# A change to a kernel

A Trainium2 kernel in Tile for eight cores. Each change is traced through the code before it is run; then its result is given, and at the end why.

## The inputs

From the reference program:

~~~python
D_MODEL = 1024
BATCH = 1
SEQ = 512
DEPTH = 2
D_FF = 2816
N_EVEN = (DEPTH + 1) // 2
N_ODD = DEPTH // 2
S5_WIDTH = D_MODEL // 2
S5_GROUP = 16
S5_GROUPS = S5_WIDTH // S5_GROUP
S5_STATE = 64
GLA_HEADS = 4
GLA_DK = D_MODEL // 4 // GLA_HEADS
GLA_DV = D_MODEL // 2 // GLA_HEADS
GLA_RANK = 16
GLA_GATE_NORM = 16.0
RET_HEADS = 8
RET_DK = D_MODEL // RET_HEADS
RET_DV = 2 * D_MODEL // RET_HEADS
ROPE_BASE = 10000.0
CHUNK = 64
EPS = 1e-6
AB_IN = S5_WIDTH + 2 * GLA_HEADS * GLA_DK + 2 * GLA_HEADS * GLA_DV + 2 * GLA_RANK
AB_OUT = S5_WIDTH + GLA_HEADS * GLA_DV
RET_IN = 2 * RET_HEADS * RET_DK + 2 * RET_HEADS * RET_DV
RET_OUT = RET_HEADS * RET_DV
kernel_name = 'hybrid_s5_gla_retention_macaron_encoder'
_first_inputs = setup_float32
_narrow_inputs = setup_float32
~~~

The reference program's inputs, by name, type and shape, before any split over the cores:

~~~text
x: bfloat16 [1, 512, 1024]
ffn1_norm: bfloat16 [2, 1024]
ffn1_w1: bfloat16 [2, 1024, 5632]
ffn1_w2: bfloat16 [2, 2816, 1024]
mix_norm: bfloat16 [2, 1024]
ffn2_norm: bfloat16 [2, 1024]
ffn2_w1: bfloat16 [2, 1024, 5632]
ffn2_w2: bfloat16 [2, 2816, 1024]
ab_w_in: bfloat16 [1, 1024, 2080]
s5_lambda_re: bfloat16 [1, 2, 32, 64]
s5_lambda_im: bfloat16 [1, 2, 32, 64]
s5_b_re: bfloat16 [1, 2, 32, 64, 16]
s5_b_im: bfloat16 [1, 2, 32, 64, 16]
s5_c_re: bfloat16 [1, 2, 32, 16, 64]
s5_c_im: bfloat16 [1, 2, 32, 16, 64]
s5_log_dt: bfloat16 [1, 2, 32]
s5_d: bfloat16 [1, 512]
s5_w_glu: bfloat16 [1, 512, 512]
gla_w_gk: bfloat16 [1, 2, 16, 256]
gla_b_gk: bfloat16 [1, 2, 256]
gla_norm: bfloat16 [1, 512]
ab_w_out: bfloat16 [1, 1024, 1024]
ret_w_in: bfloat16 [1, 1024, 6144]
ret_norm: bfloat16 [1, 2048]
ret_w_out: bfloat16 [1, 2048, 1024]
final_norm: bfloat16 [1024]
~~~

## The kernel

This version passes the check below. Parts that the changes do not touch are left out, as marked.

~~~python
import math
import numpy as np
import ml_dtypes
from concourse import mybir
import concourse.bass as bass
BF = mybir.dt.bfloat16
F32 = mybir.dt.float32
I32 = mybir.dt.int32
ACT = mybir.ActivationFunctionType
OP = mybir.AluOpType
GROUPS = [list(range(8))]
EPS = 1e-6
MAGIC = 12582912.0
TWO_PI = 6.283185
DFF = 352
_dbg = None
def input_shard_spec():
    return {}
def _tables():
    bf = lambda a: np.ascontiguousarray(a.astype(ml_dtypes.bfloat16))
    f32 = lambda a: np.ascontiguousarray(a.astype(np.float32))
    t = {}
    t["ident"] = bf(np.eye(128))
    zin = np.zeros((64, 4, 240))
    for g in range(4):
        for p in range(16):
            zin[16 * g + p, g, 112 + p] = 1
    t["zin"] = bf(zin.reshape(64, 960))
    zout = np.zeros((128, 8, 112))
    for s in range(8):
        for p in range(16):
            zout[16 * s + p, s, 48 + p] = 1
    t["zout"] = bf(zout.reshape(128, 896))
    j = np.arange(128)[:, None]
# ... lines 35 to 40 left out
    kk = np.tile(np.concatenate([np.arange(9), 8 * np.arange(64)])[None], (128, 1))
# ... lines 42 to 57 left out
def kernel(tc, ins, outs):
    nc = tc.nc
    pid = nc.partition_id()
    V, S, T = nc.vector, nc.scalar, nc.tensor
    tabs = {k: nc.inline_tensor(v, name="tab_" + k) for k, v in _tables().items()}
    out = outs[0]
    with tc.sbuf_pool(name="cst", bufs=1) as cst, tc.sbuf_pool(name="wk", bufs=2) as wk, \
            tc.sbuf_pool(name="one", bufs=1) as one, \
            tc.psum_pool(name="pmm", bufs=5) as pmm, tc.psum_pool(name="psm", bufs=3) as psm:
        def P(shape, dt=F32):
            return pmm.tile(shape, dt, name="mm")
        def Q(shape, dt=F32):
            return psm.tile(shape, dt, name="sm")
        def ld(dst, src, eng=None):
            (eng or nc.sync).dma_start(out=dst, in_=src)
        xin = cst.tile([64, 1024], BF, name="xin")
        for hf in range(2):
            ld(xin[hf * 32:(hf + 1) * 32, :], ins["x"][0, bass.ds(pid * 32 + hf * 256, 32), :])
        ident = cst.tile([128, 128], BF, name="ident")
        ld(ident[:], tabs["ident"][:, :], nc.scalar)
        grow = cst.tile([56, 128], BF, name="grow")
        for n, (nm, off) in enumerate((("ffn1_norm", 0), ("mix_norm", 16), ("ffn2_norm", 32))):
            ld(grow[off:off + 16, :], ins[nm][:, :].rearrange("l (c p) -> (l c) p", p=128), nc.scalar)
        ld(grow[48:56, :], ins["final_norm"][:].rearrange("(c p) -> c p", p=128), nc.scalar)
        def load_ffn(i, w1, w2, l):
            a = cst.tile([128, 8, 704], BF, name="w1_%d" % i, tag="w1", bufs=2)
            b = cst.tile([128, 3, 1024], BF, name="w2_%d" % i, tag="w2", bufs=2)
            for h in range(2):
                ld(a[:, :, h * DFF:(h + 1) * DFF],
                   w1[l, :, bass.ds(pid * DFF + h * 2816, DFF)].rearrange("(k p) f -> p k f", p=128))
            ld(b[:, 0:2, :], w2[l, bass.ds(pid * DFF, 256), :].rearrange("(k p) f -> p k f", p=128))
            ld(b[0:96, 2, :], w2[l, bass.ds(pid * DFF + 256, 96), :])
            return a, b
        ffw = [load_ffn(0, ins["ffn1_w1"], ins["ffn1_w2"], 0)]
        lam = []
        for nm in ("s5_lambda_re", "s5_lambda_im"):
            r = cst.tile([128, 2, 2], BF, name=nm)
            for d in range(2):
                ld(r[:, d], ins[nm][0, d, bass.ds(pid * 4, 4), :].rearrange("(gp q) n -> (q n) gp", q=2), nc.scalar)
            lam.append(r)
        ldt = cst.tile([128, 2, 2], BF, name="ldt")
        for q in range(2):
            for d in range(2):
                ld(ldt[q * 64:(q + 1) * 64, d],
                   ins["s5_log_dt"][0, d, bass.ds(pid * 4, 4)].rearrange("(gp q) -> q gp", q=2)[q].partition_broadcast(64),
                   nc.scalar)
        bmat = []
        for nm in ("s5_b_re", "s5_b_im"):
            r = cst.tile([128, 2, 2, 16], BF, name=nm)
            for d in range(2):
                ld(r[:, d], ins[nm][0, d, bass.ds(pid * 4, 4), :, :].rearrange("(gp q) n p -> (q n) gp p", q=2), nc.scalar)
            bmat.append(r)
        cmat = []
        for nm in ("s5_c_re", "s5_c_im"):
            r = cst.tile([16, 2, 4, 64], BF, name=nm)
            for d in range(2):
                ld(r[:, d], ins[nm][0, d, bass.ds(pid * 4, 4), :, :].rearrange("g p n -> p g n"), nc.scalar)
            cmat.append(r)
        dsk = cst.tile([16, 4], BF, name="dsk")
        ld(dsk[:], ins["s5_d"][0, bass.ds(pid * 64, 64)].rearrange("(g p) -> p g", p=16), nc.scalar)
        def const(nm, shape, dt):
            r = cst.tile(shape, dt, name="c_" + nm)
            ld(r[:], tabs[nm][:, :].rearrange("p (a b) -> p a b", a=shape[1]) if len(shape) == 3 else tabs[nm][:, :])
            return r
        kk = const("kk", [128, 73], F32)
        zin = const("zin", [64, 4, 240], BF)
        zout = const("zout", [128, 8, 112], BF)
        masks = const("masks", [128, 2, 128], BF)
        scan0 = const("scan0", [128, 512], F32)
        h0 = pid // 2
        win = ins["ab_w_in"]
        wa = cst.tile([128, 8, 544], BF, name="wa")
        def wa_ld(c0, n, off):
            ld(wa[:, :, c0:c0 + n], win[0, :, bass.ds(off, n)].rearrange("(k p) f -> p k f", p=128))
        for rep in range(2):
            wa_ld(rep * 64, 64, h0 * 64 + 512)
            wa_ld(128 + rep * 64, 64, h0 * 64 + 768)
        wa_ld(256, 64, pid * 64)
        wa_ld(320, 32, 2048)
        wa_ld(352, 64, pid * 64 + 1024)
        wa_ld(416, 64, h0 * 256 - pid * 64 + 1088)
        wa_ld(480, 64, pid * 64 + 1536)
        wgk = cst.tile([128, 128], BF, name="wgk")
        nc.gpsimd.memset(wgk[:], 0.0)
        bgk = cst.tile([128, 1], BF, name="bgk")
        for d in range(2):
            ld(wgk[64 + 16 * d:80 + 16 * d, d * 64:(d + 1) * 64], ins["gla_w_gk"][0, d, :, bass.ds(h0 * 64, 64)], nc.scalar)
            ld(bgk[d * 64:(d + 1) * 64, :], ins["gla_b_gk"][0, d, bass.ds(h0 * 64, 64)].unsqueeze(1), nc.scalar)
        gnr = cst.tile([64, 1], BF, name="gnr")
        ld(gnr[:], ins["gla_norm"][0, bass.ds(pid * 64, 64)].unsqueeze(1), nc.scalar)
        wglu = cst.tile([128, 8, 512], BF, name="wglu", tag="bigB")
        ld(wglu[64:128], ins["s5_w_glu"][0].rearrange("(r p) f -> p r f", p=64))
        wab = cst.tile([128, 8, 1024], BF, name="wab", tag="bigA")
        ld(wab[0:64], ins["ab_w_out"][0, 512:1024, :].rearrange("(r p) f -> p r f", p=64))
        ld(wab[64:128], ins["ab_w_out"][0, 0:512, :].rearrange("(r p) f -> p r f", p=64))
        ffw.append(load_ffn(1, ins["ffn2_w1"], ins["ffn2_w2"], 0))
        ffw.append(load_ffn(2, ins["ffn1_w1"], ins["ffn1_w2"], 1))
        wr = cst.tile([128, 8, 768], BF, name="wr", tag="bigA")
        for c0, n, off in ((0, 128, pid * 128), (128, 128, pid * 128 + 1024), (256, 256, pid * 256 + 2048),
                           (512, 256, pid * 256 + 4096)):
            ld(wr[:, :, c0:c0 + n], ins["ret_w_in"][0, :, bass.ds(off, n)].rearrange("(k p) f -> p k f", p=128))
        cosT = const("cos", [128, 512], F32)
        sinT = const("sin", [128, 512], F32)
        dec = cst.tile([128, 4, 512], BF, name="dec")
        ld(dec[:], tabs["decay"][bass.ds(pid * 128, 128), :].rearrange("p (a b) -> p a b", a=4))
        wro = cst.tile([128, 2, 1024], BF, name="wro", tag="bigB")
        ld(wro[:], ins["ret_w_out"][0, bass.ds(pid * 256, 256), :].rearrange("(k p) f -> p k f", p=128))
        rnr = cst.tile([128, 2], BF, name="rnr")
        ld(rnr[:], ins["ret_norm"][0, bass.ds(pid * 256, 256)].rearrange("(k p) -> p k", p=128), nc.scalar)
        ffw.append(load_ffn(3, ins["ffn2_w1"], ins["ffn2_w2"], 1))
        ones = cst.tile([128, 128], BF, name="ones")
        V.memset(ones[:], 1.0 / 1024)
        xT = cst.tile([128, 2, 8, 32], F32, name="xT")
# ... lines 171 to 173 left out
        for hf in range(2):
# ... lines 175 to 177 left out
        gain = cst.tile([128, 56], F32, name="gain")
        V.tensor_copy(gain[:], gps[:])
        def rsqrt(src, n, scale, tag):
            m = wk.tile([128, n], F32, name="rq_m" + tag)
            y = wk.tile([128, n], F32, name="rq_y" + tag)
            t = wk.tile([128, n], F32, name="rq_t" + tag)
            V.tensor_scalar(m[:], src, scale, EPS, OP.mult, OP.add)
            V.tensor_scalar(y[:].bitcast(I32), m[:].bitcast(I32), 1, None, OP.logical_shift_right)
            V.tensor_scalar(y[:].bitcast(I32), y[:].bitcast(I32), -1.0, 1597463007.0, OP.mult, OP.add)
            for a, b in ((-0.5, 1.5), (-0.5, 1.5), (-0.5, 1.5)):
                V.tensor_tensor(t[:], y[:], y[:], OP.mult)
                V.scalar_tensor_tensor(t[:], t[:], a, m[:], OP.mult, OP.mult)
                V.scalar_tensor_tensor(y[:], t[:], b, y[:], OP.add, OP.mult)
            return y
        def norm(hf, gi):
            sq = wk.tile([128, 256], BF, name="sq")
            xv = xT[:, hf].rearrange("p c t -> p (c t)")
            S.activation(sq[:], xv, ACT.Square)
            ms = Q([128, 32])
            for c in range(8):
                T.matmul(ms[:], ones[:], sq[:, c * 32:(c + 1) * 32], start=c == 0, stop=c == 7)
            xg = wk.tile([128, 8, 32], F32, name="xg")
            V.tensor_tensor(xg[:], xT[:, hf], gain[:, gi * 8:gi * 8 + 8].unsqueeze(2).to_broadcast([128, 8, 32]), OP.mult)
            r = rsqrt(ms[:], 32, 1.0, "n")
            h = wk.tile([128, 8, 32], BF, name="hn%d" % hf, bufs=1)
            V.tensor_tensor(h[:], xg[:], r[:].unsqueeze(1).to_broadcast([128, 8, 32]), OP.mult)
            return h
        def bcast(dst, src, **kw):
            with tc.collective(replica_groups=GROUPS, shared_outs=[dst], sems=1) as cc:
                (r,) = cc.sems
                inc = cc.remote_dma_broadcast_einops(dst, src, remote_sem=r, **kw)
                cc.wait_inc(r, inc, acquire=[dst])
        def gather(hf, gi):
            h = norm(hf, gi)
            ev = wk.tile([128, 8, 8, 32], BF, name="ev%d" % hf, bufs=1)
            bcast(ev[:], h[:], repeat="R p c t -> S p c R t")
            return ev
        def scatter(hf, part, scale):
            ss = wk.tile([128, 256], BF, name="ss%d" % hf, bufs=1)
            with tc.collective(replica_groups=GROUPS, shared_outs=[ss[:]], shared_ins=[part[:]], sems=1) as cc:
                (r,) = cc.sems
                inc = cc.remote_dma_broadcast_einops(ss[:], part[:], remote_sem=r, reduce="R p S f -> S p f", op=OP.add)
                cc.wait_inc(r, inc, acquire=[ss[:]], acquire_for_writing=[part[:]])
            xv = xT[:, hf].rearrange("p c t -> p (c t)")
            V.scalar_tensor_tensor(xv, ss[:], scale, xv, OP.mult, OP.add)
        def project_out(hf, w, kts, rhs, scale):
            part = wk.tile([128, 8, 8, 32], BF, name="part%d" % hf, bufs=1)
            for mp in range(4):
                ps = P([128, 2, 256])
                for u in range(2):
                    m = mp * 2 + u
                    for kt, kn in enumerate(kts):
                        T.matmul(ps[:, u, :], w[0:kn, kt, m * 128:(m + 1) * 128], rhs[0:kn, kt, :],
                                 start=kt == 0, stop=kt == len(kts) - 1)
                dst = part[:, :, mp * 2:mp * 2 + 2, :].rearrange("p s m t -> p m s t")
                src = ps[:].rearrange("p m (s t) -> p m s t", s=8)
                for u in range(2):
                    if (mp + u) % 2:
                        S.activation(dst[:, u], src[:, u], ACT.Copy)
                    else:
                        V.tensor_copy(dst[:, u], src[:, u])
            scatter(hf, part[:].rearrange("p s m t -> p s (m t)"), scale)
        def ffn(hf, ev, w):
            w1, w2 = w
            hid = wk.tile([128, 3, 256], BF, name="hid%d" % hf, bufs=1)
            for mt, mn in enumerate((128, 128, 96)):
                ps = P([128, 2, 256])
                for u in range(2):
                    for c in range(8):
                        T.matmul(ps[0:mn, u, :], w1[:, c, u * DFF + mt * 128:u * DFF + mt * 128 + mn],
                                 ev[:, c, :, :], start=c == 0, stop=c == 7)
                sg = wk.tile([128, 256], F32, name="sg")
                S.activation(sg[0:mn], ps[0:mn, 0, :], ACT.Silu)
                V.tensor_tensor(hid[0:mn, mt, :], sg[0:mn], ps[0:mn, 1, :], OP.mult)
            project_out(hf, w2, (128, 128, 96), hid, 0.5)
        def ffn_block(evs, i):
            for hf in range(2):
                ffn(hf, evs[hf], ffw[i])
        def s5_prepare():
            pt = {}
            f = lambda nm, shape, dt=F32: one.tile(shape, dt, name="s5_" + nm)
            dt_ = f("dt", [128, 4])
            fl = lambda t: t[:].rearrange("p a b -> p (a b)")
            S.activation(dt_[:], fl(ldt), ACT.Exp)
            lr = f("lr", [128, 4])
            V.tensor_scalar(lr[:], fl(lam[0]), -1e-4, None, OP.min)
            li = f("li", [128, 4])
            V.tensor_copy(li[:], fl(lam[1]))
            zr = f("zr", [128, 4])
            V.tensor_tensor(zr[:], lr[:], dt_[:], OP.mult)
            zi = f("zi", [128, 4])
            V.tensor_tensor(zi[:], li[:], dt_[:], OP.mult)
            def frac(dst, src, n):
                rr = one.tile(list(src.shape), F32, name="s5_fr%d" % n, tag="s5_fr%d" % min(n, 1))
                V.tensor_scalar(rr[:], src, MAGIC, MAGIC, OP.add, OP.subtract)
                V.tensor_tensor(dst, src, rr[:], OP.subtract)
            u0 = f("u0", [128, 4])
            V.tensor_scalar(u0[:], zi[:], 1.0 / (2 * math.pi), None, OP.mult)
# ... lines 276 to 334 left out
            wv = one.tile([128, 4, 2, 8, 16], BF, name="s5_wv", tag="s5_wv")
# ... lines 336 to 349 left out
            WV = f("WV", [128, 4, 2, 128], BF)
# ... lines 351 to 363 left out
            CA = f("CA", [128, 4, 2, 9, 16], BF)
# ... lines 365 to 410 left out
            TG = f("TG", [128, 4, 128], BF)
# ... lines 412 to 416 left out
            SN = f("SN", [128, 2, 4, 64])
# ... lines 418 to 429 left out
        def s5_core(pt, us, snd):
            up = P([128, 4, 64])
            for g in range(4):
                for s in range(8):
                    T.matmul(up[:, g, :], zin[:, g, 112 - 16 * s:240 - 16 * s],
                             us[:].rearrange("p (c s) -> p s c", s=8)[:, s, :], start=s == 0, stop=s == 7)
            U = one.tile([128, 4, 64], BF, name="U")
            S.activation(U[:], up[:], ACT.Copy)
            vp = P([128, 2, 4, 64])
            for dg in range(4):
                d, gp = divmod(dg, 2)
                for q in range(2):
                    for g2 in range(2):
                        g = gp * 2 + g2
                        rhs = U[:, g, :] if d == 0 else U[:, g, ::-1]
                        T.matmul(vp[g2 * 64:g2 * 64 + 64, q, dg, :], pt["WV"][:, dg, q, g2 * 64:g2 * 64 + 64], rhs,
                                 start=True, stop=True)
            f = lambda nm, shape, dt=F32: one.tile(shape, dt, name="s5c_" + nm)
            a = one.tile([128, 2, 4, 64], F32, name="s5c_a", tag="s5_wv")
            b = f("b", [128, 2, 4, 64])
            cb = pt["C"].unsqueeze(1).to_broadcast([128, 2, 4, 64])
            for q in range(2):
                V.tensor_tensor(a[:, q], vp[:, q], pt["C"], OP.mult)
                V.tensor_tensor(b[:, q], vp[:, 1 - q], pt["SN"][:, q], OP.mult)
            V.tensor_tensor(a[:], a[:], b[:], OP.add)
            z = f("z", [128, 2, 4, 64])
            fl = lambda t: t[:].rearrange("p a b c -> p (a b c)")
            V.tensor_tensor_scan(fl(z), fl(pt["rho"]), fl(a), 0.0, OP.mult, OP.add)
            for q in range(2):
                V.tensor_tensor(a[:, q], z[:, q], pt["C"], OP.mult)
                V.tensor_tensor(b[:, q], z[:, 1 - q], pt["SN"][:, q], OP.mult)
            xs = pt["xs"]
            for q in range(2):
                V.tensor_tensor(xs[:, q, :, 1:65], a[:, q], b[:, q], OP.subtract)
            yps = []
            Y = one.tile([128, 4, 64], BF, name="Y")
            for g2 in range(2):
                rows = slice(g2 * 64, g2 * 64 + 64)
                yp = P([128, 2, 64])
                for gp in range(2):
                    g = gp * 2 + g2
                    T.matmul(yp[:, gp, :], pt["TG"][:, g, :], U[:, g, :], start=True, stop=False)
                    for d in range(2):
                        dg = d * 2 + gp
                        k0 = 1 if d == 0 else 0
                        for q in range(2):
                            rhs = xs[rows, q, dg, 0:64] if d == 0 else xs[rows, q, dg, 63::-1]
                            T.matmul(yp[:, gp, :], pt["CA"][rows, dg, q, k0:k0 + 8, :].rearrange("p k q -> p (k q)"), rhs,
                                     start=False, stop=d == 1 and q == 1)
                V.tensor_copy(Y[:].rearrange("p (gp g2) c -> p g2 gp c", g2=2)[:, g2], yp[:])
            yt = P([128, 512])
            for s in range(8):
                for g in range(4):
                    T.matmul(yt[64:128, :].rearrange("p (c s) -> p s c", s=8)[:, s, :], zout[:, s, 48 - 16 * g:112 - 16 * g],
                             Y[:, g, :], start=g == 0, stop=g == 3)
            for hf in range(2):
                S.activation(snd[64:128, :, hf, :], yt[64:128, hf * 256:(hf + 1) * 256].rearrange("p (s t) -> p s t", s=8),
                             ACT.Gelu_apprx_tanh)
        def mixer_ab(evs, pt):
            q_ps, k_ps, t_ps = P([128, 512]), P([128, 512]), P([128, 512])
            for hf in range(2):
                for ps, c0, n in ((t_ps, 256, 96), (q_ps, 0, 128), (k_ps, 128, 128)):
                    for c in range(8):
                        T.matmul(ps[0:n, hf * 256:(hf + 1) * 256], wa[:, c, c0:c0 + n], evs[hf][:, c, :, :],
                                 start=c == 0, stop=c == 7)
            us = one.tile([64, 512], BF, name="us")
            S.activation(us[:], t_ps[0:64, :], ACT.Copy)
            glo = one.tile([128, 512], BF, name="glo")
            V.tensor_copy(glo[64:96, :], t_ps[64:96, :])
            q_sb = one.tile([128, 512], F32, name="q_sb", tag="q_sb")
            V.tensor_copy(q_sb[:], q_ps[:])
            k_sb = one.tile([128, 512], F32, name="k_sb", tag="k_sb")
            S.activation(k_sb[:], k_ps[:], ACT.Copy)
            z_ps = P([128, 512])
            T.matmul(z_ps[:], wgk[64:96, :], glo[64:96, :], start=True, stop=True)
            nbg = one.tile([128, 1], F32, name="nbg")
            V.tensor_scalar(nbg[:], bgk[:], -1.0, None, OP.mult)
            sp = one.tile([128, 512], F32, name="sp", tag="sp")
            S.activation(sp[:], z_ps[:], ACT.Softplus, bias=nbg[:], scale=-1.0)
            v_sb = one.tile([128, 4, 128], BF, name="v_sb")
            sog = one.tile([128, 4, 64], F32, name="sog")
            ogs = one.tile([128, 4, 64], F32, name="ogs")
            for tp in range(2):
                ps = P([128, 2, 192])
                for u in range(2):
                    for c in range(8):
                        T.matmul(ps[:, u, :], evs[tp][:, c, u * 4:u * 4 + 4, :].rearrange("p r t -> p (r t)"), wa[:, c, 352:544],
                                 start=c == 0, stop=c == 7)
                V.tensor_copy(v_sb[:, tp * 2:tp * 2 + 2, :], ps[:, :, 0:128])
# ... lines 519 to 521 left out
            Pc = one.tile([128, 512], F32, name="Pc", tag="Pc")
            V.tensor_tensor_scan(Pc[0:64, :], scan0[0:64, :], sp[0:64, :], 0.0, OP.mult, OP.add)
            V.tensor_tensor_scan(Pc[64:128, ::-1], scan0[64:128, ::-1], sp[64:128, ::-1], 0.0, OP.mult, OP.add)
            E = one.tile([128, 3, 512], F32, name="E")
            S.activation(E[:, 0, :], Pc[:], ACT.Exp, scale=-1.0 / 16)
            S.activation(E[:, 1, :], Pc[:], ACT.Exp, scale=1.0 / 16)
            dc = one.tile([128, 8], F32, name="dc")
            S.activation(dc[0:64, :], Pc[0:64, 63::64], ACT.Exp, scale=-1.0 / 16)
            S.activation(dc[64:128, :], Pc[64:128, 0::64], ACT.Exp, scale=-1.0 / 16)
            PL = one.tile([128, 512], F32, name="PL", tag="sp")
# ... lines 532 to 536 left out
            qd = one.tile([128, 512], BF, name="qd")
            ki = one.tile([128, 512], BF, name="ki")
            kd = one.tile([128, 512], BF, name="kd")
# ... lines 540 to 545 left out
            kdt = one.tile([128, 4, 128], BF, name="kdt")
            S.activation(kdt[:], kt_ps[:], ACT.Copy)
            sf_ps, sb_ps = P([128, 4, 128]), P([128, 4, 128])
            for tt in range(4):
                cs_ = slice(tt * 128, (tt + 1) * 128)
                T.matmul(sf_ps[:, tt, :], ki[0:64, cs_], qd[0:64, cs_], start=True, stop=True)
                T.matmul(sb_ps[:, tt, :], ki[64:128, cs_], qd[64:128, cs_], start=True, stop=True)
            smf = one.tile([128, 4, 128], BF, name="smf")
            smb = one.tile([128, 4, 128], BF, name="smb")
            V.tensor_tensor(smf[:], sf_ps[:], masks[:, 0, :].unsqueeze(1).to_broadcast([128, 4, 128]), OP.mult)
            V.tensor_tensor(smb[:], sb_ps[:], masks[:, 1, :].unsqueeze(1).to_broadcast([128, 4, 128]), OP.mult)
            kvp = [P([128, 4, 128]) for _ in range(2)]
            for c in range(8):
                r0 = 64 * (c % 2)
                T.matmul(kvp[c % 2][:, c // 2, :], kdt[r0:r0 + 64, c // 2, :], v_sb[r0:r0 + 64, c // 2, :], start=True, stop=True)
            st = one.tile([128, 8, 128], F32, name="st", tag="st")
            sb = one.tile([128, 8, 128], BF, name="stb")
            V.memset(sb[0:64, 0, :], 0.0)
            V.memset(sb[64:128, 7, :], 0.0)
            for n in range(7):
                for rows, c, c1 in ((slice(0, 64), n, n + 1), (slice(64, 128), 7 - n, 6 - n)):
                    kv = kvp[c % 2][rows, c // 2, :]
                    if n == 0:
                        V.tensor_copy(st[rows, c1, :], kv)
                    else:
                        V.scalar_tensor_tensor(st[rows, c1, :], st[rows, c, :], dc[rows, c:c + 1], kv, OP.mult, OP.add)
                    S.activation(sb[rows, c1, :], st[rows, c1, :], ACT.Copy)
            o_ps = P([128, 4, 128])
# ... lines 574 to 580 left out
            ss = one.tile([128, 4], F32, name="gss")
            junk = one.tile([128, 128], F32, name="junk")
# ... lines 583 to 585 left out
            gg = one.tile([128, 4, 64], BF, name="gg")
# ... lines 587 to 591 left out
            snd = one.tile([128, 8, 2, 32], BF, name="snd")
            gnf = one.tile([64, 1], F32, name="gnf")
            V.tensor_copy(gnf[:], gnr[:])
            for hf in range(2):
                V.tensor_scalar(snd[0:64, :, hf, :],
                                gt_ps[:, hf * 2:hf * 2 + 2, :].rearrange("p a (s t) -> p (a s) t", t=32),
                                gnf[:], None, OP.mult)
            s5_core(pt, us, snd)
            rcv = one.tile([128, 8, 64], BF, name="rcv")
            bcast(rcv[:], snd[:].rearrange("p s h t -> p s (h t)"), rearrange="R p S f -> S p R f")
            gl_ps = P([128, 8, 64])
            for rp in range(8):
                for r in range(8):
                    T.matmul(gl_ps[64:128, rp, :], wglu[64:128, r, rp * 64:(rp + 1) * 64], rcv[64:128, r, :],
                             start=r == 0, stop=r == 7)
            th = one.tile([128, 8, 64], F32, name="gth", tag="sp")
            S.activation(th[64:128], gl_ps[64:128], ACT.Tanh, scale=0.5)
            rc2 = one.tile([128, 8, 64], BF, name="rc2")
            V.scalar_tensor_tensor(rc2[64:128], th[64:128], 1.0, rcv[64:128], OP.add, OP.mult)
            V.tensor_copy(rc2[0:64], rcv[0:64])
            xo = P([128, 8, 64])
            for m in range(8):
                for r in range(8):
                    T.matmul(xo[:, m, :], wab[:, r, m * 128:(m + 1) * 128], rc2[:, r, :], start=r == 0, stop=r == 7)
            for hf in range(2):
                V.scalar_tensor_tensor(xT[:, hf], xo[:, :, hf * 32:(hf + 1) * 32], 0.5, xT[:, hf], OP.mult, OP.add)
        def mixer_ret(evs):
            qk = one.tile([128, 2, 512], BF, name="qkr", tag="Pc")
            v_sb = one.tile([128, 4, 256], BF, name="rv", tag="q_sb")
            sog = one.tile([128, 4, 256], BF, name="rsog", tag="k_sb")
            for hf in range(2):
                cs_ = slice(hf * 256, (hf + 1) * 256)
                ps = P([128, 2, 256])
                for u in range(2):
                    for c in range(8):
                        T.matmul(ps[:, u, :], wr[:, c, u * 128:(u + 1) * 128], evs[hf][:, c, :, :],
                                 start=c == 0, stop=c == 7)
                a = wk.tile([128, 2, 256], F32, name="rota", bufs=1)
                b = wk.tile([128, 2, 256], F32, name="rotb", bufs=1)
                bc = lambda t, r: t[r, cs_].unsqueeze(1).to_broadcast([r.stop - r.start, 2, 256])
                V.tensor_tensor(a[:], ps[:], bc(cosT, slice(0, 128)), OP.mult)
                lo, hi = slice(0, 64), slice(64, 128)
                V.tensor_tensor(b[lo], ps[hi], bc(sinT, hi), OP.mult)
                V.tensor_tensor(b[hi], ps[lo], bc(sinT, lo), OP.mult)
                V.tensor_tensor(qk[:, :, cs_], a[:], b[:], OP.add)
                for u in range(2):
                    tt = hf * 2 + u
                    pv = P([128, 512])
                    for c in range(8):
                        T.matmul(pv[:], evs[hf][:, c, u * 4:u * 4 + 4, :].rearrange("p r t -> p (r t)"), wr[:, c, 256:768],
                                 start=c == 0, stop=c == 7)
                    V.tensor_copy(v_sb[:, tt, :], pv[:, 0:256])
                    S.activation(sog[:, tt, :], pv[:, 256:512], ACT.Silu)
            stb = one.tile([128, 4, 512], BF, name="rst", tag="st")
            for jt in range(4):
                sps = P([128, 512])
                T.matmul(sps[:], qk[:, 1, jt * 128:(jt + 1) * 128], qk[:, 0, :], start=True, stop=True)
                V.tensor_tensor(stb[:, jt, :], sps[:], dec[:, jt, :], OP.mult)
            rn = one.tile([128, 2], F32, name="rn")
            V.tensor_copy(rn[:], rnr[:])
            for hf in range(2):
                ops = P([128, 2, 256])
                ss = wk.tile([128, 2], F32, name="rss")
                junk = wk.tile([128, 256], F32, name="rjunk", bufs=1)
                for u in range(2):
                    it = hf * 2 + u
                    for jt in range(4):
                        T.matmul(ops[:, u, :], stb[:, jt, it * 128:(it + 1) * 128], v_sb[:, jt, :], start=jt == 0, stop=jt == 3)
                    S.activation(junk[:], ops[:, u, :], ACT.Square, accum_out=ss[:, u:u + 1])
                r2 = rsqrt(ss[:], 2, 1.0 / 256, "r")
                gg = wk.tile([128, 2, 256], BF, name="rgg", bufs=1)
                tps = P([128, 2, 256], BF)
                for u in range(2):
                    V.scalar_tensor_tensor(gg[:, u, :], ops[:, u, :], r2[:, u:u + 1], sog[:, hf * 2 + u, :], OP.mult, OP.mult)
                    for vt in range(2):
                        T.transpose(tps[:, vt, u * 128:(u + 1) * 128], gg[:, u, vt * 128:(vt + 1) * 128], ident[:])
                oT = wk.tile([128, 2, 256], BF, name="roT", bufs=1)
                for vt in range(2):
                    V.tensor_scalar(oT[:, vt, :], tps[:, vt, :], rn[:, vt:vt + 1], None, OP.mult)
                project_out(hf, wro, (128, 128), oT, 1.0)
        dbg = (lambda i: _dbg("x%d" % i, xT[:].rearrange("p h c t -> p h (c t)"))) if _dbg else (lambda i: None)
        evs = [gather(hf, 0) for hf in range(2)]
        pt = s5_prepare()
        ffn_block(evs, 0)
        dbg(0)
        evs = [gather(hf, 2) for hf in range(2)]
        mixer_ab(evs, pt)
        dbg(1)
        evs = [gather(hf, 4) for hf in range(2)]
        ffn_block(evs, 1)
        dbg(2)
        evs = [gather(hf, 1) for hf in range(2)]
        ffn_block(evs, 2)
        dbg(3)
        evs = [gather(hf, 3) for hf in range(2)]
        mixer_ret(evs)
        dbg(4)
        evs = [gather(hf, 5) for hf in range(2)]
        ffn_block(evs, 3)
        dbg(5)
        for hf in range(2):
            h = norm(hf, 6)
# ... lines 694 to 696 left out
            fs = wk.tile([32, 1024], BF, name="fs", bufs=1)
            V.tensor_copy(fs[:], fp[:])
            fin = wk.tile([32, 8, 1024], BF, name="fin", bufs=1)
            bcast(fin[:], fs[:], repeat="R p f -> S p R f")
            nc.sync.dma_start(out=out[0, hf * 256:(hf + 1) * 256, :].rearrange("(r p) d -> p r d", p=32), in_=fin[:])
~~~

## The check

Each version is built for the chip and then run in the instruction-level simulator with its race detector on. The run must end, and the outputs must be finite and agree with the reference within bounds. A version can fail by a data race, a semaphore race, a deadlock, NaN or inf, wrong values, a read of memory that it has not written, or a refusal by the build. The simulator fills memory that was never written with NaN and refuses most reads of bytes that still belong to an earlier tile. Tile gives a tile its slot at its first write; tiles of one tag take their slots in the order in which the code first writes them, while other ready work may be reordered; a deadlock over slots is found when the kernel is built.

## Change 1, to the kernel above

~~~diff
--- before.py
+++ after.py
@@ -13,6 +13,7 @@
 MAGIC = 12582912.0
 TWO_PI = 6.283185
 DFF = 352
+PUMP = 360
 _dbg = None
 def input_shard_spec():
     return {}
@@ -79,92 +80,120 @@
         for n, (nm, off) in enumerate((("ffn1_norm", 0), ("mix_norm", 16), ("ffn2_norm", 32))):
             ld(grow[off:off + 16, :], ins[nm][:, :].rearrange("l (c p) -> (l c) p", p=128), nc.scalar)
         ld(grow[48:56, :], ins["final_norm"][:].rearrange("(c p) -> c p", p=128), nc.scalar)
-        def load_ffn(i, w1, w2, l):
-            a = cst.tile([128, 8, 704], BF, name="w1_%d" % i, tag="w1", bufs=2)
-            b = cst.tile([128, 3, 1024], BF, name="w2_%d" % i, tag="w2", bufs=2)
-            for h in range(2):
-                ld(a[:, :, h * DFF:(h + 1) * DFF],
-                   w1[l, :, bass.ds(pid * DFF + h * 2816, DFF)].rearrange("(k p) f -> p k f", p=128))
-            ld(b[:, 0:2, :], w2[l, bass.ds(pid * DFF, 256), :].rearrange("(k p) f -> p k f", p=128))
-            ld(b[0:96, 2, :], w2[l, bass.ds(pid * DFF + 256, 96), :])
+        pieces = []
+        def later(dst, src):
+            n = 2
+            for d in dst.shape:
+                n *= d
+            pieces.append((dst, src, n))
+        def pump(kb, gate=None):
+            left = kb * 1024
+            while pieces and left > 0:
+                dst, src, n = pieces.pop(0)
+                dma = nc.sync.dma_start(out=dst, in_=src)
+                if gate is not None:
+                    tc.add_manual_dep(dma.ins, gate.ins.name,
+                                      mybir.DependencyInfo(mybir.DependencyClass.Sync, mybir.DependencyReason.DATA),
+                                      reason="pace loads")
+                left -= n
+        def need(*tiles):
+            names = {t.tensor.name if hasattr(t, "tensor") else t[:].tensor.name for t in tiles}
+            while any(p[0].tensor.name in names for p in pieces):
+                pump(1)
+        def tile_ffn(i):
+            return (cst.tile([128, 8, 704], BF, name="w1_%d" % i, tag="w1", bufs=2),
+                    cst.tile([128, 3, 1024], BF, name="w2_%d" % i, tag="w2", bufs=2))
+        def load_ffn(i, w1, w2, l, step=4):
+            a, b = tile_ffn(i)
+            for k in range(0, 8, step):
+                for h in range(2):
+                    later(a[:, k:k + step, h * DFF:(h + 1) * DFF],
+                          w1[l, k * 128:(k + step) * 128, bass.ds(pid * DFF + h * 2816, DFF)].rearrange("(k p) f -> p k f", p=128))
+            for k in range(2):
+                later(b[:, k, :], w2[l, bass.ds(pid * DFF + k * 128, 128), :])
+            later(b[0:96, 2, :], w2[l, bass.ds(pid * DFF + 256, 96), :])
             return a, b
-        ffw = [load_ffn(0, ins["ffn1_w1"], ins["ffn1_w2"], 0)]
+        ffw = [load_ffn(0, ins["ffn1_w1"], ins["ffn1_w2"], 0, 8)]
+        pump(1 << 20)
+        def const(nm, shape, dt):
+            r = cst.tile(shape, dt, name="c_" + nm)
+            later(r[:], tabs[nm][:, :].rearrange("p (a b) -> p a b", a=shape[1]) if len(shape) == 3 else tabs[nm][:, :])
+            return r
+        h0 = pid // 2
+        win = ins["ab_w_in"]
+        wa = cst.tile([128, 8, 544], BF, name="wa")
+        def wa_ld(c0, n, off):
+            later(wa[:, :, c0:c0 + n], win[0, :, bass.ds(off, n)].rearrange("(k p) f -> p k f", p=128))
+        wa_ld(0, 64, h0 * 64 + 512)
+        wa_ld(128, 64, h0 * 64 + 768)
+        wa_ld(256, 64, pid * 64)
+        wa_ld(320, 32, 2048)
+        wa_ld(352, 64, pid * 64 + 1024)
+        wa_ld(416, 64, h0 * 256 - pid * 64 + 1088)
+        wa_ld(480, 64, pid * 64 + 1536)
         lam = []
         for nm in ("s5_lambda_re", "s5_lambda_im"):
             r = cst.tile([128, 2, 2], BF, name=nm)
             for d in range(2):
-                ld(r[:, d], ins[nm][0, d, bass.ds(pid * 4, 4), :].rearrange("(gp q) n -> (q n) gp", q=2), nc.scalar)
+                later(r[:, d], ins[nm][0, d, bass.ds(pid * 4, 4), :].rearrange("(gp q) n -> (q n) gp", q=2))
             lam.append(r)
         ldt = cst.tile([128, 2, 2], BF, name="ldt")
         for q in range(2):
             for d in range(2):
-                ld(ldt[q * 64:(q + 1) * 64, d],
-                   ins["s5_log_dt"][0, d, bass.ds(pid * 4, 4)].rearrange("(gp q) -> q gp", q=2)[q].partition_broadcast(64),
-                   nc.scalar)
+                later(ldt[q * 64:(q + 1) * 64, d],
+                      ins["s5_log_dt"][0, d, bass.ds(pid * 4, 4)].rearrange("(gp q) -> q gp", q=2)[q].partition_broadcast(64))
+        kk = const("kk", [128, 73], F32)
         bmat = []
         for nm in ("s5_b_re", "s5_b_im"):
             r = cst.tile([128, 2, 2, 16], BF, name=nm)
             for d in range(2):
-                ld(r[:, d], ins[nm][0, d, bass.ds(pid * 4, 4), :, :].rearrange("(gp q) n p -> (q n) gp p", q=2), nc.scalar)
+                later(r[:, d], ins[nm][0, d, bass.ds(pid * 4, 4), :, :].rearrange("(gp q) n p -> (q n) gp p", q=2))
             bmat.append(r)
         cmat = []
         for nm in ("s5_c_re", "s5_c_im"):
             r = cst.tile([16, 2, 4, 64], BF, name=nm)
             for d in range(2):
-                ld(r[:, d], ins[nm][0, d, bass.ds(pid * 4, 4), :, :].rearrange("g p n -> p g n"), nc.scalar)
+                later(r[:, d], ins[nm][0, d, bass.ds(pid * 4, 4), :, :].rearrange("g p n -> p g n"))
             cmat.append(r)
         dsk = cst.tile([16, 4], BF, name="dsk")
-        ld(dsk[:], ins["s5_d"][0, bass.ds(pid * 64, 64)].rearrange("(g p) -> p g", p=16), nc.scalar)
-        def const(nm, shape, dt):
-            r = cst.tile(shape, dt, name="c_" + nm)
-            ld(r[:], tabs[nm][:, :].rearrange("p (a b) -> p a b", a=shape[1]) if len(shape) == 3 else tabs[nm][:, :])
-            return r
-        kk = const("kk", [128, 73], F32)
+        later(dsk[:], ins["s5_d"][0, bass.ds(pid * 64, 64)].rearrange("(g p) -> p g", p=16))
+        wgk = cst.tile([128, 128], BF, name="wgk")
+        nc.gpsimd.memset(wgk[:], 0.0)
+        bgk = cst.tile([128, 1], BF, name="bgk")
+        for d in range(2):
+            later(wgk[64 + 16 * d:80 + 16 * d, d * 64:(d + 1) * 64], ins["gla_w_gk"][0, d, :, bass.ds(h0 * 64, 64)])
+            later(bgk[d * 64:(d + 1) * 64, :], ins["gla_b_gk"][0, d, bass.ds(h0 * 64, 64)].unsqueeze(1))
+        gnr = cst.tile([64, 1], BF, name="gnr")
+        later(gnr[:], ins["gla_norm"][0, bass.ds(pid * 64, 64)].unsqueeze(1))
         zin = const("zin", [64, 4, 240], BF)
         zout = const("zout", [128, 8, 112], BF)
         masks = const("masks", [128, 2, 128], BF)
         scan0 = const("scan0", [128, 512], F32)
-        h0 = pid // 2
-        win = ins["ab_w_in"]
-        wa = cst.tile([128, 8, 544], BF, name="wa")
-        def wa_ld(c0, n, off):
-            ld(wa[:, :, c0:c0 + n], win[0, :, bass.ds(off, n)].rearrange("(k p) f -> p k f", p=128))
-        for rep in range(2):
-            wa_ld(rep * 64, 64, h0 * 64 + 512)
-            wa_ld(128 + rep * 64, 64, h0 * 64 + 768)
-        wa_ld(256, 64, pid * 64)
-        wa_ld(320, 32, 2048)
-        wa_ld(352, 64, pid * 64 + 1024)
-        wa_ld(416, 64, h0 * 256 - pid * 64 + 1088)
-        wa_ld(480, 64, pid * 64 + 1536)
-        wgk = cst.tile([128, 128], BF, name="wgk")
-        nc.gpsimd.memset(wgk[:], 0.0)
-        bgk = cst.tile([128, 1], BF, name="bgk")
-        for d in range(2):
-            ld(wgk[64 + 16 * d:80 + 16 * d, d * 64:(d + 1) * 64], ins["gla_w_gk"][0, d, :, bass.ds(h0 * 64, 64)], nc.scalar)
-            ld(bgk[d * 64:(d + 1) * 64, :], ins["gla_b_gk"][0, d, bass.ds(h0 * 64, 64)].unsqueeze(1), nc.scalar)
-        gnr = cst.tile([64, 1], BF, name="gnr")
-        ld(gnr[:], ins["gla_norm"][0, bass.ds(pid * 64, 64)].unsqueeze(1), nc.scalar)
         wglu = cst.tile([128, 8, 512], BF, name="wglu", tag="bigB")
-        ld(wglu[64:128], ins["s5_w_glu"][0].rearrange("(r p) f -> p r f", p=64))
         wab = cst.tile([128, 8, 1024], BF, name="wab", tag="bigA")
-        ld(wab[0:64], ins["ab_w_out"][0, 512:1024, :].rearrange("(r p) f -> p r f", p=64))
-        ld(wab[64:128], ins["ab_w_out"][0, 0:512, :].rearrange("(r p) f -> p r f", p=64))
-        ffw.append(load_ffn(1, ins["ffn2_w1"], ins["ffn2_w2"], 0))
-        ffw.append(load_ffn(2, ins["ffn1_w1"], ins["ffn1_w2"], 1))
+        n_ab0 = len(pieces)
+        for k in (0, 4):
+            later(wglu[64:128, k:k + 4], ins["s5_w_glu"][0, k * 64:k * 64 + 256, :].rearrange("(r p) f -> p r f", p=64))
+        for lo, off in ((0, 512), (64, 0)):
+            for k in range(0, 8, 2):
+                later(wab[lo:lo + 64, k:k + 2],
+                      ins["ab_w_out"][0, off + k * 64:off + k * 64 + 128, :].rearrange("(r p) f -> p r f", p=64))
+        ffw.append(load_ffn(1, ins["ffn2_w1"], ins["ffn2_w2"], 0, 4))
+        cosT = const("cos", [128, 512], F32)
+        sinT = const("sin", [128, 512], F32)
+        dec = cst.tile([128, 4, 512], BF, name="dec")
+        later(dec[:], tabs["decay"][bass.ds(pid * 128, 128), :].rearrange("p (a b) -> p a b", a=4))
+        rnr = cst.tile([128, 2], BF, name="rnr")
+        later(rnr[:], ins["ret_norm"][0, bass.ds(pid * 256, 256)].rearrange("(k p) -> p k", p=128))
+        ffw.append(load_ffn(2, ins["ffn1_w1"], ins["ffn1_w2"], 1, 4))
         wr = cst.tile([128, 8, 768], BF, name="wr", tag="bigA")
         for c0, n, off in ((0, 128, pid * 128), (128, 128, pid * 128 + 1024), (256, 256, pid * 256 + 2048),
                            (512, 256, pid * 256 + 4096)):
-            ld(wr[:, :, c0:c0 + n], ins["ret_w_in"][0, :, bass.ds(off, n)].rearrange("(k p) f -> p k f", p=128))
-        cosT = const("cos", [128, 512], F32)
-        sinT = const("sin", [128, 512], F32)
-        dec = cst.tile([128, 4, 512], BF, name="dec")
-        ld(dec[:], tabs["decay"][bass.ds(pid * 128, 128), :].rearrange("p (a b) -> p a b", a=4))
+            later(wr[:, :, c0:c0 + n], ins["ret_w_in"][0, :, bass.ds(off, n)].rearrange("(k p) f -> p k f", p=128))
         wro = cst.tile([128, 2, 1024], BF, name="wro", tag="bigB")
-        ld(wro[:], ins["ret_w_out"][0, bass.ds(pid * 256, 256), :].rearrange("(k p) f -> p k f", p=128))
-        rnr = cst.tile([128, 2], BF, name="rnr")
-        ld(rnr[:], ins["ret_norm"][0, bass.ds(pid * 256, 256)].rearrange("(k p) -> p k", p=128), nc.scalar)
-        ffw.append(load_ffn(3, ins["ffn2_w1"], ins["ffn2_w2"], 1))
+        for k in range(2):
+            later(wro[:, k, :], ins["ret_w_out"][0, bass.ds(pid * 256 + k * 128, 128), :])
+        ffw.append(load_ffn(3, ins["ffn2_w1"], ins["ffn2_w2"], 1, 4))
         ones = cst.tile([128, 128], BF, name="ones")
         V.memset(ones[:], 1.0 / 1024)
         xT = cst.tile([128, 2, 8, 32], F32, name="xT")
@@ -182,9 +211,8 @@
             y = wk.tile([128, n], F32, name="rq_y" + tag)
             t = wk.tile([128, n], F32, name="rq_t" + tag)
             V.tensor_scalar(m[:], src, scale, EPS, OP.mult, OP.add)
-            V.tensor_scalar(y[:].bitcast(I32), m[:].bitcast(I32), 1, None, OP.logical_shift_right)
-            V.tensor_scalar(y[:].bitcast(I32), y[:].bitcast(I32), -1.0, 1597463007.0, OP.mult, OP.add)
-            for a, b in ((-0.5, 1.5), (-0.5, 1.5), (-0.5, 1.5)):
+            V.tensor_scalar(y[:].bitcast(I32), m[:].bitcast(I32), -0.5, 1595932665.0, OP.mult, OP.add)
+            for a, b in ((-0.703952253, 1.6819141), (-0.5, 1.5)):
                 V.tensor_tensor(t[:], y[:], y[:], OP.mult)
                 V.scalar_tensor_tensor(t[:], t[:], a, m[:], OP.mult, OP.mult)
                 V.scalar_tensor_tensor(y[:], t[:], b, y[:], OP.add, OP.mult)
@@ -202,19 +230,19 @@
             h = wk.tile([128, 8, 32], BF, name="hn%d" % hf, bufs=1)
             V.tensor_tensor(h[:], xg[:], r[:].unsqueeze(1).to_broadcast([128, 8, 32]), OP.mult)
             return h
-        def bcast(dst, src, **kw):
-            with tc.collective(replica_groups=GROUPS, shared_outs=[dst], sems=1) as cc:
+        def bcast(dst, src, stream, **kw):
+            with tc.collective(replica_groups=GROUPS, shared_outs=[dst], sems=1, stream=stream) as cc:
                 (r,) = cc.sems
                 inc = cc.remote_dma_broadcast_einops(dst, src, remote_sem=r, **kw)
                 cc.wait_inc(r, inc, acquire=[dst])
         def gather(hf, gi):
             h = norm(hf, gi)
             ev = wk.tile([128, 8, 8, 32], BF, name="ev%d" % hf, bufs=1)
-            bcast(ev[:], h[:], repeat="R p c t -> S p c R t")
+            bcast(ev[:], h[:], "AB"[hf], repeat="R p c t -> S p c R t")
             return ev
         def scatter(hf, part, scale):
             ss = wk.tile([128, 256], BF, name="ss%d" % hf, bufs=1)
-            with tc.collective(replica_groups=GROUPS, shared_outs=[ss[:]], shared_ins=[part[:]], sems=1) as cc:
+            with tc.collective(replica_groups=GROUPS, shared_outs=[ss[:]], shared_ins=[part[:]], sems=1, stream="AB"[hf]) as cc:
                 (r,) = cc.sems
                 inc = cc.remote_dma_broadcast_einops(ss[:], part[:], remote_sem=r, reduce="R p S f -> S p f", op=OP.add)
                 cc.wait_inc(r, inc, acquire=[ss[:]], acquire_for_writing=[part[:]])
@@ -239,6 +267,7 @@
             scatter(hf, part[:].rearrange("p s m t -> p s (m t)"), scale)
         def ffn(hf, ev, w):
             w1, w2 = w
+            need(w1, w2)
             hid = wk.tile([128, 3, 256], BF, name="hid%d" % hf, bufs=1)
             for mt, mn in enumerate((128, 128, 96)):
                 ps = P([128, 2, 256])
@@ -248,13 +277,17 @@
                                  ev[:, c, :, :], start=c == 0, stop=c == 7)
                 sg = wk.tile([128, 256], F32, name="sg")
                 S.activation(sg[0:mn], ps[0:mn, 0, :], ACT.Silu)
-                V.tensor_tensor(hid[0:mn, mt, :], sg[0:mn], ps[0:mn, 1, :], OP.mult)
+                g = V.tensor_tensor(hid[0:mn, mt, :], sg[0:mn], ps[0:mn, 1, :], OP.mult)
+                pump(PUMP, g)
             project_out(hf, w2, (128, 128, 96), hid, 0.5)
-        def ffn_block(evs, i):
+        def ffn_block(evs, i, gi):
             for hf in range(2):
                 ffn(hf, evs[hf], ffw[i])
+                if gi is not None:
+                    evs[hf] = gather(hf, gi)
         def s5_prepare():
             pt = {}
+            need(*lam, ldt, kk, *bmat, *cmat, dsk, zin)
             f = lambda nm, shape, dt=F32: one.tile(shape, dt, name="s5_" + nm)
             dt_ = f("dt", [128, 4])
             fl = lambda t: t[:].rearrange("p a b -> p (a b)")
@@ -486,18 +519,23 @@
                 S.activation(snd[64:128, :, hf, :], yt[64:128, hf * 256:(hf + 1) * 256].rearrange("p (s t) -> p s t", s=8),
                              ACT.Gelu_apprx_tanh)
         def mixer_ab(evs, pt):
+            need(wa)
+            for c0 in (0, 128):
+                nc.gpsimd.tensor_copy(wa[:, :, c0 + 64:c0 + 128], wa[:, :, c0:c0 + 64])
             q_ps, k_ps, t_ps = P([128, 512]), P([128, 512]), P([128, 512])
             for hf in range(2):
                 for ps, c0, n in ((t_ps, 256, 96), (q_ps, 0, 128), (k_ps, 128, 128)):
                     for c in range(8):
                         T.matmul(ps[0:n, hf * 256:(hf + 1) * 256], wa[:, c, c0:c0 + n], evs[hf][:, c, :, :],
                                  start=c == 0, stop=c == 7)
+            need(wgk, bgk, gnr, zout, masks, scan0, wglu, wab)
             us = one.tile([64, 512], BF, name="us")
             S.activation(us[:], t_ps[0:64, :], ACT.Copy)
             glo = one.tile([128, 512], BF, name="glo")
             V.tensor_copy(glo[64:96, :], t_ps[64:96, :])
             q_sb = one.tile([128, 512], F32, name="q_sb", tag="q_sb")
-            V.tensor_copy(q_sb[:], q_ps[:])
+            g = V.tensor_copy(q_sb[:], q_ps[:])
+            pump(2200, g)
             k_sb = one.tile([128, 512], F32, name="k_sb", tag="k_sb")
             S.activation(k_sb[:], k_ps[:], ACT.Copy)
             z_ps = P([128, 512])
@@ -553,7 +591,8 @@
             smf = one.tile([128, 4, 128], BF, name="smf")
             smb = one.tile([128, 4, 128], BF, name="smb")
             V.tensor_tensor(smf[:], sf_ps[:], masks[:, 0, :].unsqueeze(1).to_broadcast([128, 4, 128]), OP.mult)
-            V.tensor_tensor(smb[:], sb_ps[:], masks[:, 1, :].unsqueeze(1).to_broadcast([128, 4, 128]), OP.mult)
+            g = V.tensor_tensor(smb[:], sb_ps[:], masks[:, 1, :].unsqueeze(1).to_broadcast([128, 4, 128]), OP.mult)
+            pump(3200, g)
             kvp = [P([128, 4, 128]) for _ in range(2)]
             for c in range(8):
                 r0 = 64 * (c % 2)
@@ -598,7 +637,7 @@
                                 gnf[:], None, OP.mult)
             s5_core(pt, us, snd)
             rcv = one.tile([128, 8, 64], BF, name="rcv")
-            bcast(rcv[:], snd[:].rearrange("p s h t -> p s (h t)"), rearrange="R p S f -> S p R f")
+            bcast(rcv[:], snd[:].rearrange("p s h t -> p s (h t)"), "A", rearrange="R p S f -> S p R f")
             gl_ps = P([128, 8, 64])
             for rp in range(8):
                 for r in range(8):
@@ -615,7 +654,8 @@
                     T.matmul(xo[:, m, :], wab[:, r, m * 128:(m + 1) * 128], rc2[:, r, :], start=r == 0, stop=r == 7)
             for hf in range(2):
                 V.scalar_tensor_tensor(xT[:, hf], xo[:, :, hf * 32:(hf + 1) * 32], 0.5, xT[:, hf], OP.mult, OP.add)
-        def mixer_ret(evs):
+        def mixer_ret(evs, gi):
+            need(wr, wro, cosT, sinT, dec, rnr)
             qk = one.tile([128, 2, 512], BF, name="qkr", tag="Pc")
             v_sb = one.tile([128, 4, 256], BF, name="rv", tag="q_sb")
             sog = one.tile([128, 4, 256], BF, name="rsog", tag="k_sb")
@@ -669,25 +709,22 @@
                 for vt in range(2):
                     V.tensor_scalar(oT[:, vt, :], tps[:, vt, :], rn[:, vt:vt + 1], None, OP.mult)
                 project_out(hf, wro, (128, 128), oT, 1.0)
+                evs[hf] = gather(hf, gi)
         dbg = (lambda i: _dbg("x%d" % i, xT[:].rearrange("p h c t -> p h (c t)"))) if _dbg else (lambda i: None)
         evs = [gather(hf, 0) for hf in range(2)]
+        ffn_block(evs, 0, 2)
+        dbg(0)
         pt = s5_prepare()
-        ffn_block(evs, 0)
-        dbg(0)
-        evs = [gather(hf, 2) for hf in range(2)]
         mixer_ab(evs, pt)
         dbg(1)
         evs = [gather(hf, 4) for hf in range(2)]
-        ffn_block(evs, 1)
+        ffn_block(evs, 1, 1)
         dbg(2)
-        evs = [gather(hf, 1) for hf in range(2)]
-        ffn_block(evs, 2)
+        ffn_block(evs, 2, 3)
         dbg(3)
-        evs = [gather(hf, 3) for hf in range(2)]
-        mixer_ret(evs)
+        mixer_ret(evs, 5)
         dbg(4)
-        evs = [gather(hf, 5) for hf in range(2)]
-        ffn_block(evs, 3)
+        ffn_block(evs, 3, None)
         dbg(5)
         for hf in range(2):
             h = norm(hf, 6)
@@ -697,5 +734,5 @@
             fs = wk.tile([32, 1024], BF, name="fs", bufs=1)
             V.tensor_copy(fs[:], fp[:])
             fin = wk.tile([32, 8, 1024], BF, name="fin", bufs=1)
-            bcast(fin[:], fs[:], repeat="R p f -> S p R f")
+            bcast(fin[:], fs[:], "AB"[hf], repeat="R p f -> S p R f")
             nc.sync.dma_start(out=out[0, hf * 256:(hf + 1) * 256, :].rearrange("(r p) d -> p r d", p=32), in_=fin[:])
~~~

### Trace

1. Hunks in order.
 - `PUMP = 360` is added.
 - Direct loads become a list `pieces`, issued on `nc.sync` by `pump`, optionally with a dependency on a gate. The tiles touched are wa, lam, ldt, kk, bmat, cmat, dsk, wgk, bgk, gnr, rnr, the tables, wglu/wro (tag bigB), wab/wr (bigA), and w1_i/w2_i (two slots each).
 - The wa duplicate columns are no longer loaded.
 - `rsqrt` has a new seed and two iterations.
 - Every collective gets `stream` "A" or "B".
 - `need` is called before use, and `pump` after the hid product, the q_sb copy and the smb product.
 - `ffn_block` and `mixer_ret` gather per half.
 - `s5_prepare` moves behind block 0.
 - GpSimd copies the wa columns.

2. Shapes of the split loads.
 - w1 with step 4: destination `a[:, k:k+4, 352 cols]`, source rows k*128 to (k+4)*128, so k takes 4 values and p takes 128. Trips are k=0 and k=4, two halves each, which covers all 704 columns.
 - w2: two 128-row pieces and one of 96 rows at pid*DFF+256. 128+128+96 = 352.
 - wglu: rows 0..255 and 256..511, 4 by 64.
 - wab: lo=0 takes rows 512+64k for k=0,2,4,6; the last ends at 512+384+128 = 1024. lo=64 takes 0..511.
 - wro: pid*256 + k*128.
 - All match the old contents.

3. Does each reader find its bytes traced as written? Sizes in KiB, at 2 bytes per element as `later` counts.
 - wa has 416 columns, 832. The small S5 and GLA pieces with kk are near 90, zin 120, zout 224, masks 64, scan0 128, wglu 512. The sum is about 1970.
 - Block 0 pumps six times at least 360, so at least 2160. Everything through wglu and at least one wab piece of 256 is issued before `s5_prepare`. Hidden lines there that read masks or zout would still find them traced as written.
 - `need(..., wglu, wab)` in `mixer_ab` pops the rest of wab ahead of its reads.
 - `need(w1, w2)` covers each ffn. `need(wr, wro, cosT, sinT, dec, rnr)` covers retention.
 - `need` matches on tensor names, and the cst names are distinct.

4. wa columns 64..127 and 192..255 are now written by `nc.gpsimd.tensor_copy(wa[:, :, c0 + 64:c0 + 128], wa[:, :, c0:c0 + 64])`. For c0=0 the source is columns 0..63 and for c0=128 it is 128..191, exactly what `rep=1` used to load. `need(wa)` comes before, and the q and k matmuls come after. Both operands are SBUF bf16, legal for GpSimd, and each core stays in its own partitions. Columns 256..543 are loaded as before. The wgk memset is traced before its two loads.

5. Can a slot wait close a cycle on the sync queue?
 - The list order is wa, S5, GLA, tables, wglu, wab, ffw1, cos, sin, dec, rnr, ffw2, wr, wro, ffw3. Tag order is w1_0,1,2,3; wab then wr; wglu then wro, with no inversion.
 - `pump(2200, g)`: ffw1 is 1408+704 = 2112, then cos at 128 takes it past 2200.
 - `pump(3200, g)`: sin 128, dec 512, rnr, ffw2 2112 make about 2752. Then two wr pieces of 256 exceed 3200.
 - Those wr pieces are traced before the `xo` matmuls that read wab. Does that hold up the reader? The release depends on all accessors of wab, those traced later included, so wr waits for `xo`. `xo` needs rc2, wab and wglu. All wab and wglu pieces sit earlier in the queue, so nothing `xo` needs is behind wr.

6. Block 1 goes on with wr 512 and 512, wro 256 twice, then ffw3 pieces of 352.
 - The fourth pump lies in half 1, mt=0: 352 leaves 8, so a second piece goes too.
 - These need w1_1's slot, released after half 1's mt=2 matmuls. Those read w1_1, already loaded, and the ev of half 1.
 - ffw2, needed by block 2, is ahead in the queue. ffw3 itself is needed only by the last block. The output DMA is last.

7. Could a gate wait on its own load? In `add_manual_dep(dma.ins, gate.ins.name, ...)` the load is handed the name of an already traced instruction, which reads as the load depending on the gate. The direction rests on that API and no printed line contradicts it. Each gate depends on earlier work only. In block 0 the gate reads matmuls over ffw0, issued ungated by `pump(1 << 20)`. The smb gate needs wa, wgk, masks and scan0, queued before its own loads. No cycle appears.

8. `rsqrt`: 1595932665 is 0x5F1FFFF9.
 - The first step is y*(1.6819141 − 0.703952253·m·y²), and 0.703952253 × 2.38924456 = 1.681914, the matching pair.
 - Its error is below 1e-3. One ordinary Newton step squares that to about 1e-6.
 - The Trainium skill's vector engine page says integer operands are converted to fp32 and are exact only below 2^24. Bit patterns near 1.06e9 therefore round by up to 32 units, about 4e-6 relative in the seed, which the iterations shrink.
 - −0.5·i + 1.596e9 lands near 1.06e9 and fits int32. The removed shift leaves no other user. bf16 rounding dominates.

9. Gain order. Rows give gi 0,1 = ffn1, 2,3 = mix, 4,5 = ffn2, 6 = final. The new sequence is 0; block 0 gathers 2; 4; block 1 gathers 1; block 2 gathers 3; retention gathers 5; none; final 6. This equals the old 0,2,4,1,3,5,6.

10. Early gathers.
 - `evs[hf] = gather(hf, gi)` follows `ffn(hf, ...)`, whose scatter updates `xT[:, hf]`. Half 1 reads the untouched evs[1].
 - In `mixer_ret` both old evs are read only in the first hf loop, and the gather stands in the second.
 - ev0/ev1, hn0/hn1, part0/part1 and ss0/ss1 are separate per half, so streams A and B share none of them.

11. Do the streams meet in one buffer? `fin` has `bufs=1` and is written by A for hf 0, then by B for hf 1. The second fin takes its slot only after the output DMA has read the first, and `shared_outs=[dst]` makes the peers' writes wait for each core's readiness. That closes it, provided readiness does not rest on stream order. rcv has its own slot and snd is written once. All printed `bcast` callers pass the stream.

12. Space: no tile shape or buffer count grows. PSUM tags are unchanged, and the extra `Q` tiles come one at a time.

13. `_tables`, parts of `s5_prepare` and of `mixer_ab` are left out; step 3 covers their likely table reads.

14. No fault was found. The riskiest access is the early wr load into wab's slot, closed by release on all accessors and by the queue order of step 5. Behind it come `fin` across two streams and the manual dependency's direction. The forecast is a pass.

Verdict before the run: it passes the check (chance of passing: 80 in 100).

### Result

The version passed the check.

## Why change 1 passed

A near version read memory that it had not written, or went out of bounds:

~~~text
concourse.bass_interp.WorkerFailure: Worker process crashed during simulation: 1 (exit code 1), 3 (exit code 1), 5 (exit code 1), 7 (exit code 1), 8 (exit code 1)
Worker 1 raised RuntimeError: Attempt to read data for sbuf tensor wab_152 (id: 29) accessed memory that's partially uninitialized
(The other workers' errors are in this exception's `raised`, and on stderr.)
~~~

From that version to this one (the hunks that bear on the fault; 5 others are left out):

~~~diff
--- before.py
+++ after.py
@@ -97,4 +97,8 @@
                                       reason="pace loads")
                 left -= n
+        def need(*tiles):
+            names = {t.tensor.name if hasattr(t, "tensor") else t[:].tensor.name for t in tiles}
+            while any(p[0].tensor.name in names for p in pieces):
+                pump(1)
         def tile_ffn(i):
             return (cst.tile([128, 8, 704], BF, name="w1_%d" % i, tag="w1", bufs=2),
@@ -522,4 +529,5 @@
                         T.matmul(ps[0:n, hf * 256:(hf + 1) * 256], wa[:, c, c0:c0 + n], evs[hf][:, c, :, :],
                                  start=c == 0, stop=c == 7)
+            need(wgk, bgk, gnr, zout, masks, scan0, wglu, wab)
             us = one.tile([64, 512], BF, name="us")
             S.activation(us[:], t_ps[0:64, :], ACT.Copy)
@@ -527,5 +535,6 @@
             V.tensor_copy(glo[64:96, :], t_ps[64:96, :])
             q_sb = one.tile([128, 512], F32, name="q_sb", tag="q_sb")
-            V.tensor_copy(q_sb[:], q_ps[:])
+            g = V.tensor_copy(q_sb[:], q_ps[:])
+            pump(2200, g)
             k_sb = one.tile([128, 512], F32, name="k_sb", tag="k_sb")
             S.activation(k_sb[:], k_ps[:], ACT.Copy)
~~~

The easiest place to break was the turn of a load written at the top into a list entry: a tile is filled only if some `pump` issues its pieces before its readers are traced. By recount, block 0's six `pump(PUMP, g)` calls issue all of wa, the S5 and GLA pieces, the tables and wglu (1969.75 KiB as `later` counts), plus three of wab's eight 256 KiB pieces: `wab[0:64]` for k = 0, 2, 4.

The near version lacked both `need(..., wglu, wab)` and `pump(2200, g)`, and the message shows that nothing else had issued all of wab before its reader. The `xo` matmuls read `wab[:, r, ...]` for r = 0 to 7 over all 128 partitions. With the block 0 pumps printed here and no later pump, the k = 6 piece of the low rows and all four high-row pieces would still be in `pieces`; five of the near version's hunks are not printed, so that exact list is a recount on this version's lines. The message names `wab_152` as "partially uninitialized", which fits; it does not name the reading instruction, so `xo` is likely.

Here `need(wgk, bgk, gnr, zout, masks, scan0, wglu, wab)` issues those five pieces first. By count `pump(2200, g)` would also have taken them (1280 KiB), but `need` guarantees them whatever `PUMP` is. The rule, no read of unwritten memory, comes from the stated check and the message; which pieces are issued comes from the code.

Writing `wr` into wab's slot cannot destroy wab early, because the slot's release waits for all accessors of wab, `xo` included; and it does not deadlock, because everything `xo` needs from the list is issued before it.

On a chip. No chip run of this version is shown, and a pass in the simulator leaves that open.

The trace in hindsight. The forecast was right. Step 3 decided it: it named `need(..., wglu, wab)` as what issues the rest of wab; its sum of about 1970 KiB and its floor of 2160 KiB hold, and the exact issue by the end of block 0 is 2737.75 KiB. Steps 5 and 6 recount correctly (2112, then 2240; 2752.5, then 3264.5).

Step 12 is false: "the extra `Q` tiles" do not exist. There are twelve gathers before and twelve after, each with one `ms = Q([128, 32])`.

The pass settles, for the simulator, the manual dependency's direction in step 7 as far as no cycle arose, and `fin` across two streams in step 11, which rested partly on a guess about readiness. Step 3's remark on hidden reads in `s5_prepare` rested on left-out lines.

To carry over. When direct loads become a queue drained by byte budgets, count which pieces are issued before each tile's first reader is traced, and look for a by-name drain such as `need` ahead of that reader.
